# Row normalisation over overlapping full-width windows on rotating PSUM banks, a separate final-output path, and a moved boundary for cached down-projection weight sums

A Trainium2 kernel in Tile, reviewed for correctness before it was run.

## The reference

~~~python
import jax, jax.numpy as jnp
from jax import lax
import numpy as np
D_MODEL = 1024
BATCH = 1
SEQ = 2048
DEPTH = 1
DEC_BATCH = 1
DEC_SEQ = 32
PAST_LEN = 1024
CHUNK = 64
MIX_WIDTH = D_MODEL
SGU_WIDTH = MIX_WIDTH // 2
SGU_GROUPS = 4
SGU_GROUP_DIM = SGU_WIDTH // SGU_GROUPS
SGU_CHUNK = 128
DN_WIDTH = MIX_WIDTH - SGU_WIDTH
DN_HEADS = 4
DN_HEAD_DIM = DN_WIDTH // DN_HEADS
CONV_W = 4
CONV_CH = 3 * DN_WIDTH
D_FF = 4 * D_MODEL
IN_WIDTH = 2 * SGU_WIDTH + CONV_CH + DN_WIDTH + 2 * DN_HEADS
EPS = 1e-6
kernel_name = "hybrid_sgu_gdn_stream_step"
def rmsnorm(x, g):
    xf = x.astype(jnp.float32)
    y = xf * lax.rsqrt(jnp.mean(xf * xf, axis=-1, keepdims=True) + EPS)
    return (y * g.astype(jnp.float32)).astype(x.dtype)
def l2norm(x):
    xf = x.astype(jnp.float32)
    return xf * lax.rsqrt(jnp.sum(xf * xf, axis=-1, keepdims=True) + EPS)
def spatial_gating(u, v, w_s, b_s):
    B, L, _ = u.shape
    P = SGU_CHUNK if L % SGU_CHUNK == 0 else L
    n = L // P
    blk = jnp.arange(P) // CHUNK
    mask = blk[None, :] <= blk[:, None]
    w = jnp.where(mask[None], w_s[:, :P, :P], 0).astype(v.dtype)
    vb = v.reshape(B, n, P, SGU_GROUPS, SGU_GROUP_DIM)
    bias = jnp.swapaxes(b_s[:, :P], 0, 1)[None, None, :, :, None]
    s = jnp.einsum('gpq,bnqgc->bnpgc', w, vb) + bias.astype(v.dtype)
    return u * s.reshape(B, L, SGU_WIDTH)
def causal_conv(x, buf, w):
    L = x.shape[1]
    xp = jnp.concatenate([buf.astype(x.dtype), x], axis=1)
    y = xp[:, 0:L] * w[0]
    for i in range(1, CONV_W):
        y = y + xp[:, i:i + L] * w[i]
    return y, xp[:, -(CONV_W - 1):]
def gated_delta_rule(q, k, v, beta, g, s0):
    B, L, H, Dk = q.shape
    Dv = v.shape[-1]
    C = CHUNK if L % CHUNK == 0 else L
    n = L // C
    def blk(t):
        t = t.reshape((B, n, C, H) + t.shape[3:])
        return jnp.moveaxis(t, 3, 1)
    q, k, v, beta, g = blk(q), blk(k), blk(v), blk(beta), blk(g)
    gc = jnp.cumsum(g, axis=-1)
    diff = gc[..., :, None] - gc[..., None, :]
    idx = jnp.arange(C)
    incl = idx[:, None] >= idx[None, :]
    strict = idx[:, None] > idx[None, :]
    dec_incl = jnp.exp(jnp.where(incl, diff, -jnp.inf))
    dec_strict = jnp.where(strict, dec_incl, 0.0)
    kb = k * beta[..., None]
    a = jnp.einsum('bhnid,bhnjd->bhnij', kb, k) * dec_strict
    lmat = a + jnp.eye(C, dtype=a.dtype)
    rhs = jnp.concatenate([v * beta[..., None], kb * jnp.exp(gc)[..., None]], axis=-1)
    sol = lax.linalg.triangular_solve(lmat, rhs, left_side=True, lower=True, unit_diagonal=True)
    u_c, w_c = sol[..., :Dv], sol[..., Dv:]
    attn = jnp.einsum('bhnid,bhnjd->bhnij', q, k) * dec_incl
    qg = q * jnp.exp(gc)[..., None]
    kg = k * jnp.exp(gc[..., -1:] - gc)[..., None]
    glast = jnp.exp(gc[..., -1])
    xs = (jnp.moveaxis(u_c, 2, 0), jnp.moveaxis(w_c, 2, 0), jnp.moveaxis(attn, 2, 0),
          jnp.moveaxis(qg, 2, 0), jnp.moveaxis(kg, 2, 0), jnp.moveaxis(glast, 2, 0))
    def step(s, inp):
        u_i, w_i, attn_i, qg_i, kg_i, gl_i = inp
        v_new = u_i - jnp.einsum('bhck,bhkv->bhcv', w_i, s)
        o = jnp.einsum('bhck,bhkv->bhcv', qg_i, s) + jnp.einsum('bhij,bhjv->bhiv', attn_i, v_new)
        s = s * gl_i[..., None, None] + jnp.einsum('bhck,bhcv->bhkv', kg_i, v_new)
        return s, o
    s_fin, o = lax.scan(step, s0, xs)
    o = jnp.transpose(o, (1, 0, 3, 2, 4)).reshape(B, L, H, Dv)
    return o, s_fin
def mixer(h, conv_buf, s0, w_in, sgu_norm_g, sgu_w, sgu_b, conv_w, dt_bias, a_log, dn_norm_g, w_out):
    B, L, _ = h.shape
    p = h @ w_in
    o1 = 2 * SGU_WIDTH
    o2 = o1 + CONV_CH
    o3 = o2 + DN_WIDTH
    uv, qkv, z, ab = p[..., :o1], p[..., o1:o2], p[..., o2:o3], p[..., o3:]
    uv = jax.nn.gelu(uv)
    u, v = uv[..., :SGU_WIDTH], uv[..., SGU_WIDTH:]
    v = rmsnorm(v, sgu_norm_g)
    a_out = spatial_gating(u, v, sgu_w, sgu_b)
    qkv, new_buf = causal_conv(qkv, conv_buf, conv_w)
    qkv = jax.nn.silu(qkv).reshape(B, L, 3 * DN_HEADS, DN_HEAD_DIM)
    q = l2norm(qkv[:, :, :DN_HEADS]) * (DN_HEAD_DIM ** -0.5)
    k = l2norm(qkv[:, :, DN_HEADS:2 * DN_HEADS])
    vv = qkv[:, :, 2 * DN_HEADS:].astype(jnp.float32)
    abf = ab.astype(jnp.float32)
    beta = jax.nn.sigmoid(abf[..., :DN_HEADS])
    g = -jnp.exp(a_log.astype(jnp.float32)) * jax.nn.softplus(abf[..., DN_HEADS:] + dt_bias.astype(jnp.float32))
    o, s_new = gated_delta_rule(q, k, vv, beta, g, s0.astype(jnp.float32))
    zf = jax.nn.silu(z.astype(jnp.float32)).reshape(B, L, DN_HEADS, DN_HEAD_DIM)
    b_out = (rmsnorm(o, dn_norm_g) * zf).astype(h.dtype).reshape(B, L, DN_WIDTH)
    out = jnp.concatenate([a_out, b_out], axis=-1) @ w_out
    return out, new_buf, s_new, v
def trunk(x, c, conv_state, delta_state, ada_w, ada_b, norm_mix_g, norm_ffn_g, w_in, sgu_norm_g,
          sgu_w, sgu_b, conv_w, dt_bias, a_log, dn_norm_g, w_out, w_up, w_down, final_norm_g):
    convs, deltas, vrows = [], [], []
    cs = jax.nn.silu(c)
    for l in range(DEPTH):
        mod = (cs @ ada_w[l] + ada_b[l])[:, None, :]
        sh1, sc1, gt1, sh2, sc2, gt2 = jnp.split(mod, 6, axis=-1)
        h = rmsnorm(x, norm_mix_g[l]) * (1 + sc1) + sh1
        m, nb, ns, vr = mixer(h, conv_state[l], delta_state[l], w_in[l], sgu_norm_g[l], sgu_w[l], sgu_b[l],
                              conv_w[l], dt_bias[l], a_log[l], dn_norm_g[l], w_out[l])
        x = x + gt1 * m
        h = rmsnorm(x, norm_ffn_g[l]) * (1 + sc2) + sh2
        x = x + gt2 * (jnp.square(jax.nn.relu(h @ w_up[l])) @ w_down[l])
        convs.append(nb)
        deltas.append(ns.astype(x.dtype))
        vrows.append(vr)
    y = rmsnorm(x, final_norm_g)
    return y, jnp.stack(convs), jnp.stack(deltas), jnp.stack(vrows)
def setup_inputs(seed: int = 0) -> dict:
    key = jax.random.key(seed)
    ks = jax.random.split(key, 24)
    f32 = jnp.float32
    nrm = lambda k, s, sc: jax.random.normal(k, s, f32) * sc
    dt = jnp.exp(jax.random.uniform(ks[15], (DEPTH, DN_HEADS), f32, np.log(1e-3), np.log(1e-1)))
    return {
        "x_prompt": nrm(ks[0], (BATCH, SEQ, D_MODEL), 1.0),
        "x_sample": nrm(ks[1], (DEC_BATCH, DEC_SEQ, D_MODEL), 1.0),
        "c_prompt": nrm(ks[2], (BATCH, D_MODEL), 1.0),
        "c_sample": nrm(ks[3], (DEC_BATCH, D_MODEL), 1.0),
        "state_conv": nrm(ks[4], (DEPTH, DEC_BATCH, CONV_W - 1, CONV_CH), 1.0),
        "state_delta": nrm(ks[5], (DEPTH, DEC_BATCH, DN_HEADS, DN_HEAD_DIM, DN_HEAD_DIM), 0.1),
        "ada_w": nrm(ks[6], (DEPTH, D_MODEL, 6 * D_MODEL), D_MODEL ** -0.5),
        "ada_b": nrm(ks[7], (DEPTH, 6 * D_MODEL), 0.02),
        "norm_mix_g": 1.0 + nrm(ks[8], (DEPTH, D_MODEL), 0.02),
        "norm_ffn_g": 1.0 + nrm(ks[9], (DEPTH, D_MODEL), 0.02),
        "w_in": nrm(ks[10], (DEPTH, D_MODEL, IN_WIDTH), D_MODEL ** -0.5),
        "sgu_norm_g": 1.0 + nrm(ks[11], (DEPTH, SGU_WIDTH), 0.02),
        "sgu_w": nrm(ks[12], (DEPTH, SGU_GROUPS, SGU_CHUNK, SGU_CHUNK), SGU_CHUNK ** -0.5),
        "sgu_b": nrm(ks[13], (DEPTH, SGU_GROUPS, SGU_CHUNK), 0.02),
        "conv_w": nrm(ks[14], (DEPTH, CONV_W, CONV_CH), CONV_W ** -0.5),
        "dt_bias": dt + jnp.log(-jnp.expm1(-dt)),
        "a_log": jnp.log(jax.random.uniform(ks[16], (DEPTH, DN_HEADS), f32, 1.0, 16.0)),
        "dn_norm_g": 1.0 + nrm(ks[17], (DEPTH, DN_HEAD_DIM), 0.02),
        "w_out": nrm(ks[18], (DEPTH, MIX_WIDTH, D_MODEL), MIX_WIDTH ** -0.5),
        "w_up": nrm(ks[19], (DEPTH, D_MODEL, D_FF), D_MODEL ** -0.5),
        "w_down": nrm(ks[20], (DEPTH, D_FF, D_MODEL), D_FF ** -0.5),
        "final_norm_g": 1.0 + nrm(ks[21], (D_MODEL,), 0.02),
    }
def reference(x_prompt, x_sample, c_prompt, c_sample, state_conv, state_delta, ada_w, ada_b, norm_mix_g,
              norm_ffn_g, w_in, sgu_norm_g, sgu_w, sgu_b, conv_w, dt_bias, a_log, dn_norm_g, w_out, w_up,
              w_down, final_norm_g):
    conv0 = jnp.zeros((DEPTH, x_prompt.shape[0], CONV_W - 1, CONV_CH), x_prompt.dtype)
    delta0 = jnp.zeros((DEPTH, x_prompt.shape[0], DN_HEADS, DN_HEAD_DIM, DN_HEAD_DIM), jnp.float32)
    y_prompt, prompt_conv, prompt_delta, _ = trunk(
        x_prompt, c_prompt, conv0, delta0, ada_w, ada_b, norm_mix_g, norm_ffn_g, w_in, sgu_norm_g,
        sgu_w, sgu_b, conv_w, dt_bias, a_log, dn_norm_g, w_out, w_up, w_down, final_norm_g)
    y_sample, sample_conv, sample_delta, sample_sgu_v = trunk(
        x_sample, c_sample, state_conv, state_delta, ada_w, ada_b, norm_mix_g, norm_ffn_g, w_in, sgu_norm_g,
        sgu_w, sgu_b, conv_w, dt_bias, a_log, dn_norm_g, w_out, w_up, w_down, final_norm_g)
    return (y_prompt, y_sample, prompt_conv, prompt_delta, sample_conv, sample_delta, sample_sgu_v)
_drawn_inputs = setup_inputs
def setup_inputs(seed=0):
    import zlib
    import numpy as np
    out = dict(_drawn_inputs(seed))
    spreads = {}
    factors = {'norm_ffn_g': 3.59, 'sgu_b': 7.951, 'dn_norm_g': 8.0, 'final_norm_g': 2.803}
    for name, (base, spread) in spreads.items():
        noise = np.random.default_rng([zlib.crc32(name.encode()), seed]).standard_normal(out[name].shape)
        drawn = base * np.exp(spread * noise) if base else spread * noise
        out[name] = __import__('jax').numpy.asarray(drawn.astype(out[name].dtype))
    for name, factor in factors.items():
        out[name] = (out[name] * factor).astype(out[name].dtype)
    return out
~~~

## The kernel before

This version passed the check below.

Parts that the change does not touch are left out, as marked.

~~~python
import heapq
import numpy as np
import concourse.bass as bass
import concourse.tile as tile
from concourse import mybir
F32 = mybir.dt.float32
F32R = mybir.dt.float32r
AF = mybir.ActivationFunctionType
ALU = mybir.AluOpType
ET = mybir.EngineType
PSUM = bass.MemoryType.PSUM
DRAM = bass.MemoryType.DRAM
P = 128
D = 1024
KT = 8
NP_ = 2048
NS = 32
T = NP_ + NS
H = 4
EPS = 1e-6
NEG = -1.0e30
GROUPS = [[(0, 512), (512, 512)], [(0, 400), (400, 400), (800, 256)]]
T0 = [0, 1024]
TW = [1024, 1056]
CHUNKS = [list(range(0, 8)), list(range(8, 17))]
WZ = 260
G = 260
NB = T // (2 * G)
SETTLE = 6
SLABW = 8 * WZ
NC_ = 17
SLOT = 1056
HALF = 528
NSLOT = 28
PE, DVE, ACT, POOL, DMA, NONE = range(6)
TABLES = {AF.Silu: "silu", AF.Gelu_apprx_tanh: "gelu", AF.Exp: "exp", AF.Ln: "ln"}
DMA_LATENCY = 3500
SPARE = 400
ROW_SPARE = 1200
LATENCY = {(PE, DVE): 230, (PE, ACT): 230, (PE, POOL): 230, (DVE, PE): 380, (DVE, DVE): 130, (DVE, ACT): 160,
           (DVE, POOL): 190, (DVE, DMA): 150, (ACT, PE): 370, (ACT, DVE): 175, (ACT, ACT): 180, (ACT, POOL): 210,
           (ACT, DMA): 150, (POOL, PE): 390, (POOL, DVE): 100, (POOL, ACT): 130, (POOL, POOL): 130, (POOL, DMA): 100}
PORT = 100
CHAIN, INV, LOCAL, EVAC, GEMM, IDLE = range(6)
ORDER = [list(range(10)), [0, 2, 3, 4, 5, 6, 7, 1, 8, 9]]
# ... lines 46 to 86 left out
class View:
# ... lines 88 to 106 left out
    def re(self, pat, **k):
# ... lines 108 to 128 left out
        return self.step("rearrange", np.broadcast_to(np.uint8(0), shape), self.reg, pat, **k)
    def bc(self, shape):
        return self.step("broadcast_to", np.broadcast_to(np.uint8(0), shape), self.reg, list(shape))
    def pbc(self, n):
# ... lines 133 to 143 left out
class Op:
    __slots__ = ("eng", "cost", "lat", "fn", "npred", "succ", "prio", "table", "port", "ready", "start", "spare")
    def __init__(self, eng, cost, lat, fn, prio, table):
        self.eng, self.cost, self.lat, self.fn, self.prio, self.table = eng, cost, lat, fn, prio, table
        self.npred, self.succ, self.ready, self.start = 0, [], 0.0, 0.0
        self.spare = SPARE if eng == PE and prio == GEMM else 0.0
class Program:
    def __init__(self):
        self.ops = []
        self.prio = EVAC
    def at(self, prio):
        prog = self
        class At:
# ... lines 157 to 160 left out
        return At()
    def op(self, eng, cost, fn, outs, ins, lat=0.0, table=None, after=()):
        i = len(self.ops)
        preds = set(after)
# ... lines 165 to 179 left out
    def schedule(self):
# ... lines 181 to 191 left out
        def release(i, t):
# ... lines 193 to 195 left out
            else:
                heapq.heappush(wait[o.eng], (t, i))
        def finish(i, start, end):
            o = ops[i]
            o.start = start
# ... lines 201 to 215 left out
        while True:
            best = None
            for e in range(5):
# ... lines 219 to 224 left out
                if wait[e]:
                    at, i = wait[e][0]
                    at = max(free[e], at, shared if ops[i].port else 0.0)
                    t = at if t is None else min(t, at)
# ... lines 229 to 258 left out
class Kern:
    def __init__(self, tc, i, o):
        self.tc, self.nc, self.i, self.o = tc, tc.nc, i, o
        self.p = Program()
    def act(self, out, in_, func, scale=None, bias=None, accum=None):
        nc = self.nc
        c = (52 if in_.whole else 94) + 0.833 * out.n
# ... lines 266 to 274 left out
    def tt(self, out, a, b, op, eng=DVE):
# ... lines 276 to 283 left out
        self.p.op(eng, c, lambda: e.tensor_tensor(out=R(out), in0=R(a), in1=R(b), op=op), [out], [a, b])
    def stt(self, out, a, s, b, op0, op1):
        nc = self.nc
        c = 68 + 1.042 * out.n + (62 if isinstance(s, View) else 0)
        self.p.op(DVE, c, lambda: nc.vector.scalar_tensor_tensor(out=R(out), in0=R(a), scalar=R(s), in1=R(b), op0=op0, op1=op1),
                  [out], [a, s, b])
    def ts(self, out, a, s1, op0, s2=None, op1=None, eng=DVE):
        kw = {} if op1 is None else {"op1": op1}
        c = 68 + (1.042 if a.whole else 0.521) * out.n + 62 * sum(isinstance(s, View) for s in (s1, s2))
# ... lines 293 to 310 left out
    def dma(self, out, in_, n=None):
# ... lines 312 to 315 left out
        self.p.op(DMA, max(500, x), lambda: nc.sync.dma_start(out=R(out), in_=R(in_)), [out], [in_], lat=DMA_LATENCY + min(0, x - 500))
    def mms(self, calls, cost):
        nc = self.nc
        def fn():
            for out, l, r, kw in calls:
                nc.tensor.matmul(R(out), R(l), R(r), **kw)
        shape = (calls[0][1].shape[0], calls[0][1].n)
        self.p.op(PE, cost, fn, [c[0] for c in calls], [x for c in calls for x in c[1:3]], table=shape)
    def mm(self, out, lhsT, rhs, cost=None, start=True, stop=True, **kw):
        c = cost or 9 + 4 * rhs.n / 2.4
        self.mms([(out, lhsT, rhs, dict(start=start, stop=stop, **kw))], c)
    def tr(self, out, in_, ident):
        nc = self.nc
        self.p.op(PE, 114, lambda: nc.tensor.transpose(R(out), R(in_), R(ident)), [out], [in_, ident])
# ... lines 330 to 332 left out
    def sbuf(self, name, shape, dtype=F32):
        t = self.per.tile(list(shape), dtype, name=name)
        return Mem(int(np.prod(shape[1:]))).view(0, shape, lambda: t)
    def dram(self, name, shape, dtype=F32):
        t = self.dr.tile(list(shape), dtype, name=name)
        return Mem(int(np.prod(shape[1:])), shape[0]).view(0, shape, lambda: t)
    def slot(self, s, lo, shape):
        n = int(np.prod(shape[1:]))
        assert lo + n <= SLOT, (s, lo, shape)
# ... lines 342 to 350 left out
    def era(self, s, dtype):
        box = self.slots[s]
        def fn():
            box["t"] = self.slp.tile([P, SLOT], dtype, tag=f"s{s}", name=f"s{s}")
        self.p.op(NONE, 0.0, fn, [box["m"].view(0, (P, SLOT), None)], [])
    def bank(self, tag):
# ... lines 357 to 360 left out
        def fn():
            cell["t"] = self.psp.tile([P, 512], F32, tag=f"b{b}", name=f"{tag}{b}")
# ... lines 363 to 375 left out
    def slab(self, src, n):
# ... lines 377 to 379 left out
        def fn():
            cell["h"] = self.slabs.tile([P, SLABW], F32R, tag=f"wh{k}", name="wh")
            cell["l"] = self.slabs.tile([P, SLABW], F32R, tag=f"wl{k}", name="wl")
# ... lines 383 to 408 left out
    def run(self):
        tc, nc = self.tc, self.nc
        engines = {ET.PE, ET.DVE, ET.Activation, ET.Pool, ET.SP}
        with (
            tc.tile_pool(name="per", bufs=1) as self.per,
            tc.tile_pool(name="slabs", bufs=1, reuse_waits="tile") as self.slabs,
            tc.tile_pool(name="slots", bufs=1, reuse_waits="tile") as self.slp,
            tc.tile_pool(name="dram", bufs=1, space=DRAM) as self.dr,
            tc.tile_pool(name="ps", bufs=1, space=PSUM) as self.psp,
# ... lines 418 to 425 left out
    def setup(self):
# ... lines 427 to 462 left out
        rg("td", [(9, 576)], (P, 9, 32))
        self.TZ = self.slot(10, 0, (P, 8, 64))
        self.z1 = self.slot(10, 512, (P, 8, 32))
        self.xacc = self.slot(11, 0, (P, 512))
        rg("of", [(11, 512), (11, 768)], (P, 2, P))
        rg("bo", [(12, 0), (12, 256)], (P, 256))
# ... lines 469 to 471 left out
        rg("vn", [(13, 512), (13, 640)], (P, P))
        sl = self.slot
        self.S = [sl(13, 768, (P, P)), sl(13, 896, (P, P)), sl(14, 0, (P, P)), sl(14, 128, (P, P))]
        self.Ss = sl(14, 256, (P, P))
        self.triu = sl(14, 384, (P, P))
        self.mask = sl(14, 512, (P, P))
        for n, ring in enumerate(("sml", "smc", "smv")):
            rg(ring, [(14, 640 + 48 * n + 16 * e) for e in range(3)], (P, 16))
        self.wsT = sl(15, 0, (P, H, P))
# ... lines 481 to 501 left out
        rg("yo", hv(20), (P, 512))
        self.row = sl(24, 0, (P, SLOT))
        rg("ada", [(s, 0) for s in range(4)], (P, 1024))
        self.raws += [sl(6, 0, (P, SLABW // 2))]
        rg("adr", [(0, 0), (1, 0), (2, 0), (7, 0)], (P, 1024))
        self.arow = sl(13, 0, (P, 512))
        dt = self.dram
        self.kq_d = [dt(f"kq_d{h}", [P, 2, T]) for h in range(H)]
        self.v_d = [dt(f"v_d{h}", [P, T]) for h in range(H)]
        self.z_d = [dt(f"z_d{h}", [P, T]) for h in range(H)]
        self.gc_d = [dt(f"gc_d{f}", [H * 9, P]) for f in range(2)]
        self.pk_d = [[dt(f"pk_d{h}_{b}", [P, 3, 256]) for b in range(9)] for h in range(H)]
        self.us_d = [[dt(f"us_d{h}_{f}", [P, 1024 + NS]) for f in range(2)] for h in range(H)]
        self.h1_d = [dt(f"h1_d{k}", [P, TW[1]]) for k in range(KT)]
        self.nd_d = [[dt(f"nd_d{h}_{f}", [64 + 2 * f, 256]) for f in range(2)] for h in range(H)]
        self.ud_d = [dt(f"ud_d{e}", [9, 4, 1024]) for e in range(2)]
        self.nud = 0
        self.s_d = dt("s_d", [P, H, T])
        self.mix_d = [[dt(f"mix_d{f}_{k}", [P, TW[f]]) for k in range(KT)] for f in range(2)]
        self.x2_d = [dt(f"x2_d{k}", [P, T]) for k in range(KT)]
        self.r2_d = dt("r2_d", [P, T])
        self.th_d = [[dt(f"th_d{e}_{i}", [P, 4, G]) for i in range(7)] for e in range(2)]
        self.su_d = [[[dt(f"su_d{s}_{i}{e}", [P, 512]) for e in range(2)] for i in range(4)] for s in range(16)]
        self.sd_d = [[dt(f"sd_d{u}_{i}", [P, 512]) for i in range(4)] for u in range(16)]
        self.ssq = [None, None]
    def startup(self):
        i, c = self.i, self.dma
        c(self.craw, i["cT"])
        self.act(self.cs, self.craw, AF.Silu)
        self.fill(self.ones, 1.0, DVE)
        self.fill(self.mhalf, -0.5, DVE)
        xr = [[8, 9, 10, 11], [4, 5, 7, 12]]
        x = [[self.slot(s, lo, (P, 512)) for s in xr[g] for lo in (0, HALF)] for g in range(2)]
        load = lambda g: [c(x[g][k], self.x_src(0)(k, 512 * g, 512)) for k in range(KT)]
        row = [self.row[:, 512 * g : 512 * g + 512] for g in range(2)]
        def stats(g):
            acc = row[g]
            self.act(acc, x[g][0], AF.Square)
            for k in range(1, KT):
                sq = self.half("E")
                self.act(sq, x[g][k], AF.Square)
                self.tt(acc, acc, sq, ALU.add, DVE if g == 0 or k % 2 else POOL)
            self.rms_row([acc], 512, acc)
        load(0)
        k1 = self.slot(13, 512, (P, 248))
        c(k1, i["k1"])
        self.adab = k1[:, :96].re("p (j k q) -> p j k q", j=6, k=KT)
        self.cp(self.nrm, k1[:, 96:120].re("p (n k) -> p n k", n=3))
        self.cp(self.ident, k1[:, 120:248])
        stats(0)
        self.sq = self.slab_list()
        self.sn = self.slab(*self.sq.pop(0))
        z = [self.next_slab(), self.sn]
        ps = [self.bank("C") for _ in range(2)]
        for e in range(2):
            self.fill(ps[e], 0.0, DVE)
        zs = [self.bank(t) for t in "gggL"]
        for k in range(KT):
            self.ada_first(k, ps[k % 2])
            self.h_tile(0, 0, k, x[0][k], row[0], self.a1, 0)
            for h in range(H):
                self.gemm_k(zs[h][:, :512], *z[h // 2], h % 2, 0, 0, k)
# ... lines 564 to 567 left out
        for k in range(KT):
            self.h_tile(0, 1, k, x[1][k], row[1], self.a1, 0)
        self.next_slab()
        self.consts()
    def consts(self):
        i = self.i
        ld = lambda v, src: self.dma(v, src, 4 * int(np.prod(v.shape)))
        bc = lambda v, n: self.dma(v, i[n].partition_broadcast(P))
        with self.p.at(GEMM):
            ld(self.wsT, i["wsT"])
            self.fill(self.wsT[64:128, :, 0:64], 0.0)
            bc(self.sgub, "sgub")
            bc(self.sgug, "sgug")
            ld(self.triu, i["triu"])
            ld(self.mask, i["mask"])
            ld(self.convw, i["convw"])
            ld(self.sconv, i["sconv"])
            ld(self.dngc, i["dngc"])
            bc(self.dtb, "dtb")
            bc(self.alog, "alog")
            for h in range(H):
                self.fill(self.S[h], 0.0)
            self.fill(self.halo, 0.0)
            self.fill(self.ab, 0.0)
            zero = self.slot(4, 0, (P, 1024))[:36]
            self.fill(zero, 0.0)
            for d in self.ud_d:
                self.dma(d.re("c a x -> (c a) x"), zero)
            self.fill(self.z0, 0.0)
    def ada_first(self, f, ps):
        ws = []
        for e in range(2):
            w = self.new("ada")
            self.dma(w, self.i["ada0"][f, :, 1024 * e : 1024 * e + 1024])
            ws.append(w)
        for e in range(2):
            self.mms([(ps[32 * s : 32 * s + 2, :256], self.cs[:, 4 * e + s, :], ws[e][:, 256 * s : 256 * s + 256],
                       dict(start=(e == 0), stop=(e == 1), tile_position=(0, 32 * s), skip_group_check=True))
                      for s in range(4)], 480)
        ar = self.arow[:, 256 * (f % 2) : 256 * (f % 2) + 256]
        self.act(ar, ps[:, :256], AF.Copy)
        for e in range(2):
            self.tr(ps[:, 256 + 128 * e : 384 + 128 * e], ar[:, 128 * e : 128 * e + 128], self.ident)
        m = self.modc[:, 0:2, f]
        for s in range(4):
            part = ps[:, 256:512].re("p (e s r) -> p e s r", e=2, s=4)[:, :, s, 0:2]
            self.tt(m, part, self.adab[:, 0:2, f] if s == 0 else m, ALU.add)
        self.ts(self.a1[:, f], m[:, 1], 1.0, ALU.add, self.nrm[:, 0, f : f + 1], ALU.mult)
    def ada(self, j, tag, bank):
        ps = self.bank(bank)
        self.fill(ps, 0.0, DVE)
        for k2 in range(0, KT, 2):
            calls = []
            for k in (k2, k2 + 1):
                ws = []
                for e in range(2):
                    w = self.new(tag)
                    self.dma(w, self.i["adaw"][j - 1, k, :, 1024 * e : 1024 * e + 1024])
                    ws.append(w)
                calls += [(ps[32 * s : 32 * s + 2, :], self.cs[:, k, :], ws[s // 2][:, 512 * (s % 2) : 512 * (s % 2) + 512],
                           dict(start=(k == 0), stop=(k == KT - 1), tile_position=(0, 32 * s), skip_group_check=True))
                          for s in range(4)]
            self.mms(calls, 1750)
        self.act(self.arow, ps, AF.Copy)
        pt = self.bank(bank)
        for b in range(4):
            self.tr(pt[:, 128 * b : 128 * b + 128], self.arow[:, 128 * b : 128 * b + 128], self.ident)
        sel = pt.re("p (b s r) -> p b s r", b=4, s=4)[:, :, :, 0:2]
        v = lambda t: t[:, 2 * j : 2 * j + 2].re("p e (f b) q -> p b (e f) q", f=2)
        for b in range(4):
            self.tt(v(self.modc)[:, b], sel[:, b], v(self.adab)[:, b], ALU.add)
    def scale_col(self, out, kind, n):
        for q in range(2):
            self.stt(out[:, :, q], self.modc[:, kind, :, q], 1.0, self.nrm[:, n, :], ALU.add, ALU.mult)
    def rms_row(self, acc, w, out, spare=0.0):
        ps = self.bank("M")
        calls = []
        for e in range(0, w, P):
            n = min(P, w - e)
            for b, a in enumerate(acc):
                calls.append((ps[:n, e // P : e // P + 1], a[:, e : e + n], self.ones[:, 0:1],
                              dict(start=(b == 0), stop=(b == len(acc) - 1))))
        self.mms(calls, 100 + 110 * len(calls))
        self.p.ops[-1].spare = spare
        r = self.rcol[0]
        self.rcol.append(self.rcol.pop(0))
        full, rest = w // P, w % P
        parts = [(P, slice(0, full))] + ([(rest, slice(full, full + 1))] if rest else [])
        for n, c in parts:
            self.ts(r[:n, c], ps[:n, c], 1.0 / D, ALU.mult, EPS, ALU.add)
            self.tt(r[:n, c], r[:n, c], self.mhalf[:n, c], ALU.pow, POOL)
        pr = self.bank("M")
        for e in range(0, w, P):
            n = min(P, w - e)
            self.tr(pr[:, e : e + n], r[:n, e // P : e // P + 1].bc((n, P)), self.ident[:n, :n])
        if out is None:
            return pr[:, :w]
        self.act(out, pr[:, :w], AF.Copy)
        return out
    def rsqrt_small(self, r, m):
        p, n = m.shape
        self.tt(r, m, self.mhalf[:p, :n], ALU.pow, POOL)
    def x_src(self, hf):
        return lambda k, o, w: self.i["xT"][k, :, T0[hf] + o : T0[hf] + o + w]
    def x_stats(self, hf):
        for g, (o, w) in enumerate(GROUPS[hf]):
            acc = self.xacc[:, :w]
            for k in range(KT):
                x = self.half("E", w)
                self.dma(x, self.x_src(hf)(k, o, w))
                if k == 0:
                    self.act(acc, x, AF.Square)
                else:
                    self.act(x, x, AF.Square)
                    self.tt(acc, acc, x, ALU.add, POOL)
            self.rms_row([acc], w, acc, ROW_SPARE)
            for k in range(KT):
                x = self.half("E", w)
                self.dma(x, self.x_src(hf)(k, o, w))
                self.h_value(hf, g, k, x, acc, self.a1, 0)
                self.dma(self.h1_d[k][:, o : o + w], x)
    def h_tile(self, hf, g, k, x, r, a, kind):
# ... lines 690 to 693 left out
    def split(self, bh, bl, x, eng=DVE):
        self.act(bh, x, AF.Copy)
        self.tt(bl, x, bh.f32(), ALU.subtract, eng)
    def h_value(self, hf, g, k, x, r, a, kind):
        self.tt(x, x, r, ALU.mult, POOL if k % 3 == 2 else DVE)
        for so, sw, q in segs(hf, g):
            s = slice(so, so + sw)
            c, b = a[:, k, q : q + 1], self.modc[:, kind, k, q : q + 1]
            if k % 4 == 1 and not kind:
                self.ts(x[:, s], x[:, s], c, ALU.mult, b, ALU.add, POOL)
            elif kind or k % 4 == 3:
                self.act(x[:, s], x[:, s], AF.Identity, scale=c, bias=b)
            else:
                self.ts(x[:, s], x[:, s], c, ALU.mult, b, ALU.add)
    def h_group(self, hf, g, src, r, a, kind):
        o, w = GROUPS[hf][g]
# ... lines 710 to 720 left out
    def mixers(self):
        for hf in range(2):
            self.v_stage(hf)
            with self.p.at(CHAIN):
                self.gates(hf)
            fm = ["k0", "q0", "v0", "k1", "q1", "v1", "k2", "q2", "v2", "k3", "q3", "v3"]
            have, due = 0, []
            for s in ORDER[hf][:8]:
# ... lines 729 to 731 left out
                for m in range(2):
                    if s < 2:
                        for g in range(1 - hf, len(GROUPS[hf])):
                            self.z_out(hf, g, 2 * s + m, self.gemm(hf, g, wh, wl, m))
                        have += 1
# ... lines 737 to 914 left out
    def delta_local(self, hf, h, nb):
# ... lines 916 to 929 left out
        for b, cl in self.batches(hf):
            n = len(cl)
            t0, w = self.chunk(cl[0])
            W = n * w
# ... lines 934 to 982 left out
    def delta_inv(self, hf, h, nb):
# ... lines 984 to 986 left out
        M = nb[:, :1024].re("p (c i) -> p c i", c=8)
# ... lines 988 to 1071 left out
    def delta_chain(self, hf, h):
        c0 = CHUNKS[hf][0]
        nch = len(CHUNKS[hf])
        S = self.S[h]
        bat = self.batches(hf)
        def load(b, cl):
            n = len(cl)
            t0, w = self.chunk(cl[0])
            W = n * w
# ... lines 1081 to 1092 left out
        for bi in range(len(bat)):
# ... lines 1094 to 1096 left out
            if n == 1:
                self.dma(self.o["dp"][h], S)
                S = self.Ss
# ... lines 1100 to 1131 left out
    def delta_out(self, hf, h, cl, of, so, f, t1):
        n = len(cl)
        t0, w = self.chunk(cl[0])
        W = n * w
# ... lines 1136 to 1195 left out
    def h2_values(self, b):
# ... lines 1197 to 1200 left out
        for k in range(4):
# ... lines 1202 to 1215 left out
            self.tt(t1, b12, b11, ALU.subtract)
            put(2, t1)
            self.tt(b12, b22, b12, ALU.subtract)
            put(3, b12)
            put(4, b21)
            put(5, b22)
            t2 = self.new("fe")
            self.tt(t2, b22, t1, ALU.subtract)
            put(1, t2)
            self.tt(t1, b21, t2, ALU.subtract)
            put(6, t1)
    def h2_load(self, b):
        for i in range(7):
# ... lines 1229 to 1232 left out
    def turn(self, ring):
        x = ring.pop(0)
        ring.append(x)
        return x
    def raw(self, ring, src):
# ... lines 1238 to 1244 left out
    def up_weights(self, b, s):
# ... lines 1246 to 1252 left out
        def sum_(i, x):
            if b == 0:
                hl = self.operand(self.uw, x)
                for e in range(2):
                    self.dma(self.su_d[s][i][e], hl[e].f32())
            else:
                hl = self.turn(self.uw)
                for e in range(2):
                    self.dma(hl[e].f32(), self.su_d[s][i][e])
            out.append(hl)
        plain = lambda q, x: out.append(self.operand(self.uw, x if b == 0 else self.raw(self.uraw, quad(q))))
        if b:
            s1 = s2 = s3 = s4 = a11 = a12 = a22 = None
        plain(0, a11)
        sum_(1, s2)
        sum_(0, s1)
        if b == 0:
            s3 = self.turn(self.uraw) if len(self.uraw) > 6 else a11
            self.tt(s3, a11, a21, ALU.subtract, POOL)
        sum_(2, s3)
        if b == 0:
            s4 = s2
            self.tt(s4, a12, s2, ALU.subtract, POOL)
        sum_(3, s4)
        plain(1, a12)
        plain(3, a22)
        return out
    def down_weights(self, b, u):
        quad = lambda q: self.i["w_d"][u, q]
        if self.plain(b, u // 2):
            a = [self.raw(self.draw, quad(q)) for q in range(4)]
            out = [self.operand(self.dw, x) for x in a]
            if b == 0 and u % 2 == 0:
                a11, a12, a21, a22 = a
                for i, (o, x, y, op) in enumerate(((a22, a21, a22, ALU.add), (a21, a11, a21, ALU.subtract),
                                                   (a11, a22, a11, ALU.subtract), (a12, a12, a11, ALU.subtract))):
                    self.tt(o, x, y, op, POOL)
                    self.dma(self.sd_d[u][(0, 2, 1, 3)[i]], o)
            return out
        return self.down_sums(b, u)
    def down_sums(self, b, u):
        quad = lambda q: self.i["w_d"][u, q]
        get = lambda x: self.raw(self.draw, x)
        sd = self.sd_d[u]
        if b == 1 and u % 2:
            a11, a12, a21, a22 = (get(quad(q)) for q in range(4))
            s1, s2 = (self.turn(self.draw) for _ in range(2))
            self.tt(s1, a21, a22, ALU.add, POOL)
            self.dma(sd[0], s1)
            self.tt(a21, a11, a21, ALU.subtract, POOL)
            self.dma(sd[2], a21)
            self.tt(s2, s1, a11, ALU.subtract, POOL)
            self.dma(sd[1], s2)
            for x in (a11, a21, s2, a12, s1, a22):
                yield self.operand(self.dw, x)
            self.tt(a12, a12, s2, ALU.subtract, POOL)
            self.dma(sd[3], a12)
            yield self.operand(self.dw, a12)
        else:
            for x in (quad(0), sd[2], sd[1], quad(1), sd[0], quad(3), sd[3]):
                yield self.operand(self.dw, get(x))
    def plain(self, b, q):
        return b == 0 or (b, q) == (NB - 1, 7)
    def feed_forward(self):
        sl = self.slot
        cell = {}
        def fn():
            for k in range(2):
                cell[k] = [self.slabs.tile([P, SLABW], F32R, tag=f"w{x}{k}", name=f"w{x}") for x in "hl"]
        view = lambda k, e: self.wmem[k][e].view(0, (P, SLABW), lambda: cell[k][e])
        wv = [[view(k, e) for e in range(2)] for k in range(2)]
        self.p.op(NONE, 0.0, fn, [v for w in wv for v in w], [])
        self.uw = [tuple(wv[k][e][:, 512 * j : 512 * j + 512] for e in range(2)) for k in (self.nslab % 2, (self.nslab + 1) % 2) for j in range(4)]
        for s in (3, 4, 5, 8, 9, 10, 11, 17, 18, 19, 20, 24, 27):
            self.era(s, F32R)
        at = lambda n: slice(G * (n // 7), G * (n // 7) + G)
        self.hp = [[(self.BH[n % 7][:, at(n)], self.BL[n % 7][:, at(n)]) for n in range(4 * i, 4 * i + 4)] for i in range(7)]
        piece = lambda v, e: v[:, G * e : G * e + G]
        pairs = [(self.BH[7], self.BL[7])] + [(sl(x, 0, (P, SLOT)), sl(y, 0, (P, SLOT))) for x, y in ((17, 18), (19, 20))]
        pairs = [(piece(x, e), piece(y, e)) for x, y in pairs for e in range(4)]
        pairs += [(piece(x, e), piece(x, e + 2)) for x in (sl(s, 0, (P, SLOT)) for s in (11, 24, 2)) for e in range(2)]
        self.rp8, self.rpa, self.rpb = pairs[:16], pairs[10:], pairs[:10]
        two = lambda s: [sl(s, 512 * e, (P, 512)) for e in range(2)]
        self.dw = [(x, y) for s, t in ((4, 5), (8, 9), (10, 3)) for x, y in zip(two(s), two(t))]
        self.uw.append(tuple(two(27)))
        self.uraw = two(0) + two(1) + two(2)
        self.draw = [self.raw1[0][:, 512 * e : 512 * e + 512] for e in range(2)] + two(21)
        self.acc = [[sl(12 + m // 2, G * (2 * (m % 2) + g), (P, G)) for g in range(2)] for m in range(KT)]
        self.fbanks = list(range(8))
        self.h2_load(0)
        def up(b, s, ops):
            self.ffn_up(b, s, self.up_weights(b, s), ops)
            if (b, s) == (0, 15):
# ... lines 1346 to 1351 left out
        for b in range(NB):
# ... lines 1353 to 1355 left out
            for q in range(8):
# ... lines 1357 to 1360 left out
                then = {}
                for u, _ in enumerate(self.ffn_down8(b, q, ops) if self.plain(b, q) else self.ffn_down(b, q, ops)):
                    if q < 7 and u < 2:
                        up(b, 2 * q + 2 + u, then)
                ops = then
    def take(self):
        b = self.fbanks.pop(0)
        self.banks["f"] = [b]
        return b, self.bank("f")[:, :G]
    def give(self, *banks):
        self.fbanks += [b for b, _ in banks]
    def ffn_up(self, b, s, w, ops):
        e = s % 2
        def product(n, i, ps, start):
            for k in range(4):
                c = slice(128 * k, 128 * k + 128)
                with self.p.at(GEMM):
                    self.mm3(ps[1], w[n][0][:, c], w[n][1][:, c], *self.hp[i][k], start and k == 0, k == 3, skip_group_check=True)
        def place(m, g):
            if self.plain(b, s // 2):
                return self.new("fk")
            return self.new("fr") if e else self.keep[g][m]
        def finish(m, g, t, src=None):
            self.act(t, t if src is None else src, AF.Relu)
            self.act(t, t, AF.Square)
            self.hidden(b, s, m, g, t, ops)
        if s == 0:
            self.keep = [[self.new("fk") for _ in range(2)] for _ in range(2)]
        W = self.take()
        product(0, 0, W, True)
        p1 = self.new("fp")
        self.act(p1, W[1], AF.Copy)
        Z = self.take()
        product(1, 1, Z, True)
# ... lines 1395 to 1397 left out
        X = self.take()
# ... lines 1399 to 1401 left out
        Y = self.take()
# ... lines 1403 to 1419 left out
    def hidden(self, b, s, m, g, t, ops):
        def put(name, x):
            ring = self.rp8 if b == 0 else self.rpb if s % 2 else self.rpa
            ops.setdefault(name, {})[m] = self.operand(ring, x)
# ... lines 1424 to 1459 left out
    def ffn_down(self, b, q, ops):
# ... lines 1461 to 1478 left out
        for u in range(2):
# ... lines 1480 to 1484 left out
            hi = [m + 4 for m in lo]
            B2 = [self.take() for _ in lo]
            product("T3", B2, True, w[u])
            add(B2, hi, 1, True)
            product("T2", B1[u], False, w[u])
            add(B1[u], hi, 0, True)
            B3 = [self.take() for _ in lo]
            product("B21", B3, True, w[u])
            add(B3, lo, 0, last=True)
            self.give(*B3)
            product("T1", B1[u], False, w[u])
            add(B1[u], hi, 1, last=True)
            product("T4", B2, False, w[u])
            add(B2, hi, 0, last=True)
            self.give(*B2)
            product("B22", B1[u], False, w[u])
            add(B1[u], lo, 1, True, True)
            self.give(*B1[u])
            yield
# ... lines 1504 to 1506 left out
    def ffn_down8(self, b, q, ops):
        w = {}
        for g, u in ((0, 0), (0, 1), (1, 0), (1, 1)) if b else ((0, 0), (1, 0), (0, 1), (1, 1)):
            if u not in w:
                w[u] = self.down_weights(b, 2 * q + u)
            for i in range(2):
                for j in range(2):
                    m = 4 * i + 2 * u + j
                    ps = self.take()
                    for e in range(2):
                        wh, wl = w[u][2 * i + e]
                        for k in range(2):
                            c = slice(256 * k + 128 * j, 256 * k + 128 * j + 128)
                            with self.p.at(GEMM):
                                self.mm3(ps[1], wh[:, c], wl[:, c], *ops[(e, g)][k], e == k == 0, e == k == 1)
                    self.add(b, q, m, g, ps[1], True)
                    self.give(ps)
                    if q == 7:
# ... lines 1525 to 1529 left out
        if b:
            yield
    def square(self, b, m, g):
        end = (b, g) == (NB - 1, 1)
        a = self.acc[m][g]
        if self.ssq[g] is None or self.ssq[g][0] != b:
            sa = self.new("fs")
            self.ssq[g] = [b, sa]
            self.act(sa, a, AF.Square)
            return
        x = self.new("fp" if end and m == 7 else "fx")
        self.act(x, a, AF.Square)
        sa = self.ssq[g][1]
        if end and m in (6, 7):
            self.ssq[g].append(x)
        else:
            self.tt(sa, sa, x, ALU.add, DVE if end else POOL)
    def final(self, b, g, sq):
        t0 = 2 * G * b + G * g
        end = (b, g) == (NB - 1, 1)
        r = self.rms_row(sq, G, None if end else sq[0], 0.0 if end else ROW_SPARE)
        for m in range(KT):
            a, n = self.acc[m][g], self.nrm[:, 2, m : m + 1]
            with self.p.at(GEMM):
                if end:
                    if m % 2 == 0:
                        y = self.slot(6 + m // 4, 2 * G * (m // 2 % 2), (P, 2, G))
                    self.stt(y[:, m % 2], a, n, r, ALU.mult, ALU.mult)
                    if m % 2:
                        self.dma(self.o["yT"][m - 1 : m + 1, :, t0 : t0 + G].rearrange("m p t -> p m t"), y)
                    continue
                if m % 2 == 0 and (b < NB - 1 or m < 6):
                    self.tt(a, a, r, ALU.mult, POOL)
                    self.act(a, a, AF.Copy, scale=n)
                else:
                    self.stt(a, a, n, r, ALU.mult, ALU.mult)
                with self.p.at(LOCAL):
                    self.dma(self.o["yT"][m, :, t0 : t0 + G], a)
def layout(x_prompt, x_sample, c_prompt, c_sample, state_conv, state_delta, ada_w, ada_b, norm_mix_g, norm_ffn_g,
           w_in, sgu_norm_g, sgu_w, sgu_b, conv_w, dt_bias, a_log, dn_norm_g, w_out, w_up, w_down, final_norm_g):
    ac = np.ascontiguousarray
    a = {}
    a["xT"] = np.concatenate([x_prompt[0], x_sample[0]], 0).T.reshape(KT, P, T)
    a["cT"] = np.stack([c_prompt[0], c_sample[0]], -1).reshape(KT, P, 2).transpose(1, 0, 2)
    a["ada0"] = ada_w[0][:, :2048].reshape(KT, P, 2, KT, P).transpose(3, 1, 0, 2, 4).reshape(KT, P, 2048)
    a["adaw"] = ada_w[0][:, 2048:].reshape(KT, P, 2, 2048).transpose(2, 0, 1, 3)
    col = lambda v: v.reshape(-1, P).T
    norms = [col(g) for g in (norm_mix_g[0], norm_ffn_g[0], final_norm_g)]
    a["k1"] = np.concatenate([np.repeat(col(ada_b[0]), 2, 1)] + norms + [np.eye(P, dtype=np.float32)], 1)
    w = w_in[0]
    u, v, q, k, vv, z, ab = (w[:, s:e] for s, e in (
        (0, 512), (512, 1024), (1024, 1536), (1536, 2048), (2048, 2560), (2560, 3072), (3072, 3080)))
    lay = lambda m: m.reshape(KT, P, -1).transpose(1, 0, 2).reshape(P, -1)
    a["w_v"] = np.stack([lay(np.concatenate([v[:, 256 * s : 256 * s + 256], ab[:, 4 * s : 4 * s + 4]], 1)) for s in range(2)])
    hd = lambda m, h: m[:, 128 * h : 128 * h + 128]
    cols = [hd(z, h) for h in range(H)] + [hd(m, h) for h in range(H) for m in (k, q, vv)] + [hd(u, g) for g in range(4)]
    a["w_b"] = np.stack([lay(np.concatenate(cols[2 * s : 2 * s + 2], 1)) for s in range(10)])
    a["w_o"] = np.stack([lay(w_out[0][:, 256 * s : 256 * s + 256]) for s in range(4)])
    a["w_u"] = w_up[0].reshape(2, 4, P, 16, 2, P).transpose(3, 4, 0, 2, 1, 5).reshape(16, 4, P, 512)
    a["w_d"] = w_down[0].reshape(8, 2, 2, P, 2, 2, 2, P).transpose(0, 5, 4, 1, 3, 2, 6, 7).reshape(16, 4, P, 512)
# ... lines 1590 to 1597 left out
    a["s0"] = state_delta[0, 0]
    a["triu"] = np.triu(np.ones((P, P), np.float32))
    a["mask"] = np.where(np.triu(np.ones((P, P), bool)), 0.0, NEG).astype(np.float32)
    a["eye16"] = np.eye(16, dtype=np.float32).reshape(-1)
    return {n: ac(t) for n, t in a.items()}
OUTS = {"yT": (KT, P, T), "conv": (2, P, 12, 3), "dp": (H, P, P), "ds": (H, P, P), "sv": (NS, 512)}
def unlayout(r):
    ac = np.ascontiguousarray
    y = r["yT"].reshape(D, T).T
    cv = [ac(r["conv"][q].transpose(2, 1, 0).reshape(1, 1, 3, 1536)) for q in range(2)]
    return (ac(y[:NP_])[None], ac(y[NP_:])[None], cv[0], r["dp"][None, None], cv[1], r["ds"][None, None], r["sv"][None, None])
# ... lines 1609 to 1611 left out
def kernel(**inputs):
# ... lines 1613 to 1616 left out
    aps = {n: nc.dram_tensor(n, a.shape, mybir.dt.from_np(a.dtype), kind="ExternalInput").ap() for n, a in arrays.items()}
    aps.update({n: nc.dram_tensor(n, s, F32, kind="ExternalOutput").ap() for n, s in OUTS.items()})
    with tile.TileContext(nc) as tc:
        body(tc, **aps)
    r = run_bass_kernel_spmd(nc, [arrays], core_ids=[0])
    return unlayout({n: np.asarray(r.results[0][n]) for n in OUTS})
~~~

## The change

The change makes `rms_row` work in windows of 128 tokens only, letting the last window overlap its neighbour, so that one vector instruction and one Pool instruction serve the whole row. It issues the column-sum matmuls one accumulator at a time, so that early accumulators are summed before the late ones are ready, and it takes rotating feed-forward banks for them. The last output group gets its own `final_end`, which applies the norm weight before the row factor arrives and divides the rest over ScalarE, VectorE and Pool. Weight sums for odd `u` above 8 move from block 1 to block 0, and the two slab allocations are separated.

~~~diff
--- before.py
+++ after.py
@@ -523,8 +523,9 @@
         self.th_d = [[dt(f"th_d{e}_{i}", [P, 4, G]) for i in range(7)] for e in range(2)]
         self.su_d = [[[dt(f"su_d{s}_{i}{e}", [P, 512]) for e in range(2)] for i in range(4)] for s in range(16)]
         self.sd_d = [[dt(f"sd_d{u}_{i}", [P, 512]) for i in range(4)] for u in range(16)]
         self.ssq = [None, None]
+        self.fbanks = None
     def startup(self):
         i, c = self.i, self.dma
         c(self.craw, i["cT"])
         self.act(self.cs, self.craw, AF.Silu)
@@ -639,32 +640,35 @@
     def scale_col(self, out, kind, n):
         for q in range(2):
             self.stt(out[:, :, q], self.modc[:, kind, :, q], 1.0, self.nrm[:, n, :], ALU.add, ALU.mult)
     def rms_row(self, acc, w, out, spare=0.0):
-        ps = self.bank("M")
-        calls = []
-        for e in range(0, w, P):
-            n = min(P, w - e)
-            for b, a in enumerate(acc):
-                calls.append((ps[:n, e // P : e // P + 1], a[:, e : e + n], self.ones[:, 0:1],
-                              dict(start=(b == 0), stop=(b == len(acc) - 1))))
-        self.mms(calls, 100 + 110 * len(calls))
-        self.p.ops[-1].spare = spare
+        at = list(range(0, w - P + 1, P))
+        if w % P:
+            at.append(w - P)
+        ps = self.row_bank()
+        for b, a in enumerate(acc):
+            calls = [(ps[:, j : j + 1], a[:, e : e + P], self.ones[:, 0:1], dict(start=(b == 0), stop=(b == len(acc) - 1), skip_group_check=True))
+                     for j, e in enumerate(at)]
+            self.mms(calls, 100 + 110 * len(calls))
+            self.p.ops[-1].spare = spare
         r = self.rcol[0]
         self.rcol.append(self.rcol.pop(0))
-        full, rest = w // P, w % P
-        parts = [(P, slice(0, full))] + ([(rest, slice(full, full + 1))] if rest else [])
-        for n, c in parts:
-            self.ts(r[:n, c], ps[:n, c], 1.0 / D, ALU.mult, EPS, ALU.add)
-            self.tt(r[:n, c], r[:n, c], self.mhalf[:n, c], ALU.pow, POOL)
-        pr = self.bank("M")
-        for e in range(0, w, P):
-            n = min(P, w - e)
-            self.tr(pr[:, e : e + n], r[:n, e // P : e // P + 1].bc((n, P)), self.ident[:n, :n])
+        n = len(at)
+        self.ts(r[:, :n], ps[:, :n], 1.0 / D, ALU.mult, EPS, ALU.add)
+        self.tt(r[:, :n], r[:, :n], self.mhalf[:, :n], ALU.pow, POOL)
+        pr = self.row_bank()
+        for j, e in enumerate(at):
+            self.tr(pr[:, e : e + P], r[:, j : j + 1].bc((P, P)), self.ident)
         if out is None:
             return pr[:, :w]
         self.act(out, pr[:, :w], AF.Copy)
         return out
+    def row_bank(self):
+        if self.fbanks is None:
+            return self.bank("M")
+        b, ps = self.take()
+        self.fbanks.append(b)
+        return ps
     def rsqrt_small(self, r, m):
         p, n = m.shape
         self.tt(r, m, self.mhalf[:p, :n], ALU.pow, POOL)
     def x_src(self, hf):
@@ -1281,9 +1285,9 @@
         quad = lambda q: self.i["w_d"][u, q]
         if self.plain(b, u // 2):
             a = [self.raw(self.draw, quad(q)) for q in range(4)]
             out = [self.operand(self.dw, x) for x in a]
-            if b == 0 and u % 2 == 0:
+            if b == 0 and (u % 2 == 0 or u > 8):
                 a11, a12, a21, a22 = a
                 for i, (o, x, y, op) in enumerate(((a22, a21, a22, ALU.add), (a21, a11, a21, ALU.subtract),
                                                    (a11, a22, a11, ALU.subtract), (a12, a12, a11, ALU.subtract))):
                     self.tt(o, x, y, op, POOL)
@@ -1293,9 +1297,9 @@
     def down_sums(self, b, u):
         quad = lambda q: self.i["w_d"][u, q]
         get = lambda x: self.raw(self.draw, x)
         sd = self.sd_d[u]
-        if b == 1 and u % 2:
+        if b == 1 and u % 2 and u < 8:
             a11, a12, a21, a22 = (get(quad(q)) for q in range(4))
             s1, s2 = (self.turn(self.draw) for _ in range(2))
             self.tt(s1, a21, a22, ALU.add, POOL)
             self.dma(sd[0], s1)
@@ -1315,14 +1319,14 @@
         return b == 0 or (b, q) == (NB - 1, 7)
     def feed_forward(self):
         sl = self.slot
         cell = {}
-        def fn():
-            for k in range(2):
-                cell[k] = [self.slabs.tile([P, SLABW], F32R, tag=f"w{x}{k}", name=f"w{x}") for x in "hl"]
+        def fn(k):
+            cell[k] = [self.slabs.tile([P, SLABW], F32R, tag=f"w{x}{k}", name=f"w{x}") for x in "hl"]
         view = lambda k, e: self.wmem[k][e].view(0, (P, SLABW), lambda: cell[k][e])
         wv = [[view(k, e) for e in range(2)] for k in range(2)]
-        self.p.op(NONE, 0.0, fn, [v for w in wv for v in w], [])
+        for k in range(2):
+            self.p.op(NONE, 0.0, lambda k=k: fn(k), wv[k], [])
         self.uw = [tuple(wv[k][e][:, 512 * j : 512 * j + 512] for e in range(2)) for k in (self.nslab % 2, (self.nslab + 1) % 2) for j in range(4)]
         for s in (3, 4, 5, 8, 9, 10, 11, 17, 18, 19, 20, 24, 27):
             self.era(s, F32R)
         at = lambda n: slice(G * (n // 7), G * (n // 7) + G)
@@ -1547,25 +1551,35 @@
     def final(self, b, g, sq):
         t0 = 2 * G * b + G * g
         end = (b, g) == (NB - 1, 1)
         r = self.rms_row(sq, G, None if end else sq[0], 0.0 if end else ROW_SPARE)
+        if end:
+            return self.final_end(t0, r)
         for m in range(KT):
             a, n = self.acc[m][g], self.nrm[:, 2, m : m + 1]
             with self.p.at(GEMM):
-                if end:
-                    if m % 2 == 0:
-                        y = self.slot(6 + m // 4, 2 * G * (m // 2 % 2), (P, 2, G))
-                    self.stt(y[:, m % 2], a, n, r, ALU.mult, ALU.mult)
-                    if m % 2:
-                        self.dma(self.o["yT"][m - 1 : m + 1, :, t0 : t0 + G].rearrange("m p t -> p m t"), y)
-                    continue
                 if m % 2 == 0 and (b < NB - 1 or m < 6):
                     self.tt(a, a, r, ALU.mult, POOL)
                     self.act(a, a, AF.Copy, scale=n)
                 else:
                     self.stt(a, a, n, r, ALU.mult, ALU.mult)
                 with self.p.at(LOCAL):
                     self.dma(self.o["yT"][m, :, t0 : t0 + G], a)
+    def final_end(self, t0, r):
+        y = [self.slot(6 + m // 2, 2 * G * (m % 2), (P, 2, G)) for m in range(4)]
+        put = lambda m: self.dma(self.o["yT"][2 * m : 2 * m + 2, :, t0 : t0 + G].rearrange("m p t -> p m t"), y[m])
+        row = self.new("fr")
+        with self.p.at(GEMM):
+            for m in range(KT):
+                self.act(y[m // 2][:, m % 2], self.acc[m][1], AF.Copy, scale=self.nrm[:, 2, m : m + 1])
+        self.act(row, r, AF.Copy)
+        for m in (0, 1):
+            self.tt(y[0][:, m], y[0][:, m], row, ALU.mult, POOL)
+        for m in (1, 2, 3):
+            for e in range(2):
+                self.tt(y[m][:, e], y[m][:, e], r, ALU.mult)
+            put(m)
+        put(0)
 def layout(x_prompt, x_sample, c_prompt, c_sample, state_conv, state_delta, ada_w, ada_b, norm_mix_g, norm_ffn_g,
            w_in, sgu_norm_g, sgu_w, sgu_b, conv_w, dt_bias, a_log, dn_norm_g, w_out, w_up, w_down, final_norm_g):
     ac = np.ascontiguousarray
     a = {}
~~~

## The check

The check is the build for the chip, then a run in the instruction-level simulator with its race detector on. The run must end, and the outputs must be finite and agree with the reference within bounds. The ways it can end:

A. it passes
B. a data race: two accesses to the same memory (SBUF, PSUM or DRAM) that nothing orders, a PSUM bank conflict among them
C. a semaphore race: a wait that different increments can meet, or an increment or clear that is not ordered with a wait and can change what the wait sees
D. deadlock or hang: instructions wait on each other for ever, whether the build finds the cycle, the simulator stops, or the run times out
E. NaN or inf turns up in an output or on the way
F. wrong values: finite, but they differ from the reference by more than the check allows
G. a read of memory that was never written or still holds another tile's data, or an access out of bounds
H. the build refuses the kernel: no space, an operand or instruction that the hardware rules do not allow, or a check of the builder such as low-precision accumulation
I. the chip stops the program with an error

## The review, before the run

**Window arithmetic.** The widths in view are 512, 400, 256 and G = 260. For 400, `at` is 0, 128, 256, 272; for 260 it is 0, 128, 132. No width is below 128, so `w - P` is never negative. The column count stays at 2, 3 or 4, as in the old code. All 128 partitions of `ps[:, :n]` are written before `self.ts` reads them. Overlapping transposes into `pr` write equal values in PE order when the sums are right.

**Banks.** `row_bank` returns the old "M" bank until `feed_forward` sets `fbanks`. After that it pops a free bank and appends it at once. The next taker gets a new tile of that tag, ordered by the program's memory tracking and by Tile. `take` gives 260 columns, and the last transpose ends at 132 + 128 = 260. The `final` calls are left out; they likely come after `give`, so the list is not empty.

**Accumulation flags in `rms_row`.** The loop used to be window outside, accumulator inside, so each column finished its group before the next `start`. It is now `for b, a in enumerate(acc)` outside and windows inside, with `start=(b == 0)` on every column and `skip_group_check=True`.

All columns lie in one bank and cover all four quadrants. The Trainium skill's PSUM page says a starting matmul clears the written-bits of the whole 2 KiB bank on the quadrants it touches, not only of its own columns. With one accumulator this is harmless.

The last group has three. `square` does `self.ssq[g].append(x)` for m = 6 and 7 when `end`, so the list is `[sa, x6, x7]`, where `sa` holds m = 0..5. The call site is omitted, but the old loop and `sq[0]` fit this list. Tracing G = 260:

- b = 0: column 0 starts. Column 1 starts and clears column 0's bit. Column 2 starts and clears column 1's. Only column 2's bit is left set.
- b = 1: columns 0 and 1 find clear bits and overwrite `sa` with `x6`. Column 2 adds.
- b = 2: all three columns add `x7`.

Columns 0 and 1 therefore hold only `x6 + x7`, about a quarter of the sum of squares, and the inverse root is about twice too large. The last transpose covers columns 132..259 with the right factor, so group tokens 0..131 are wrong. With t0 = 3·520 + 260 = 1820 these are prompt tokens 1820..1951. That is 132 of 2048 rows of `y_prompt` at about double size, finite but far from the reference. The sample tokens at 2048..2079 fall in the good column. The group check that could object to interleaved starts is switched off.

**`final_end`.** Slots 6 and 7 hold four [P, 2, G] views ending at 1040 ≤ 1056, the same bytes as before. The VectorE multiplies have one PSUM operand, `r`. Pool uses the SBUF copy `row`, so it never touches PSUM. Every `put(m)` follows both of its multiplies through tracked views. `AF.Copy` with a per-partition scale was already in use.

**Down weights.** Block 0 is always `plain`, so `down_weights(0, u)` runs for every u. Even u and u = 9, 11, 13, 15 are stored there; u = 1, 3, 5, 7 are still computed in block 1 by `u % 2 and u < 8`. No sum is read before it is stored. The index order (0, 2, 1, 3) matches S1 = a21 + a22, a11 − a21, S1 − a11 and a12 − S2 in `down_sums`. The in-place sums follow the `operand` splits in program order.

**Slab allocation.** `lambda k=k: fn(k)` binds each index, and both ops declare their own `wv[k]` as outputs. The tags and tile count are unchanged.

**Least trusted place:** the `start=(b == 0)` matmuls in `rms_row` when `acc` has more than one entry. The simulator follows the written-bits, so it should show the lost partial sums. The remaining doubt is in the omitted call site.

Chances: A 0.14, B 0.02, C 0.01, D 0.03, E 0.01, F 0.73, G 0.03, H 0.02, I 0.01.

Forecast: F

## The result

The version gave wrong values.

~~~text
output 0 (1, 2048, 1024): relative error 2.499e-01 (under 2e-2 is asked for); farthest at (0, 1931, 612): 62.01252746582031 for 30.627609252929688
output 1 (1, 32, 1024): relative error 2.876e-06 (under 2e-2 is asked for); farthest at (0, 16, 67): -4.205312252044678 for -4.2053937911987305
output 2 (1, 1, 3, 1536): relative error 5.482e-07 (under 2e-2 is asked for); farthest at (0, 0, 0, 965): 1.4520015716552734 for 1.4519987106323242
output 3 (1, 1, 4, 128, 128): relative error 2.920e-06 (under 2e-2 is asked for); farthest at (0, 0, 3, 38, 67): 0.4544057548046112 for 0.45439958572387695
output 4 (1, 1, 3, 1536): relative error 5.896e-07 (under 2e-2 is asked for); farthest at (0, 0, 2, 240): -1.6069859266281128 for -1.6069823503494263
output 5 (1, 1, 4, 128, 128): relative error 2.939e-06 (under 2e-2 is asked for); farthest at (0, 0, 3, 27, 82): 0.4533967077732086 for 0.4533933699131012
output 6 (1, 1, 32, 512): relative error 7.260e-07 (under 2e-2 is asked for); farthest at (0, 0, 26, 285): 5.292013645172119 for 5.291993618011475
~~~

## The repair

A later version passed the same check. Against the failing version:

~~~diff
--- before.py
+++ after.py
@@ -640,19 +640,19 @@
     def scale_col(self, out, kind, n):
         for q in range(2):
             self.stt(out[:, :, q], self.modc[:, kind, :, q], 1.0, self.nrm[:, n, :], ALU.add, ALU.mult)
     def rms_row(self, acc, w, out, spare=0.0):
         at = list(range(0, w - P + 1, P))
         if w % P:
             at.append(w - P)
         ps = self.row_bank()
         for b, a in enumerate(acc):
-            calls = [(ps[:, j : j + 1], a[:, e : e + P], self.ones[:, 0:1], dict(start=(b == 0), stop=(b == len(acc) - 1), skip_group_check=True))
+            calls = [(ps[:, j : j + 1], a[:, e : e + P], self.ones[:, 0:1], dict(start=(b == 0 and j == 0), stop=(b == len(acc) - 1), skip_group_check=True))
                      for j, e in enumerate(at)]
             self.mms(calls, 100 + 110 * len(calls))
             self.p.ops[-1].spare = spare
         r = self.rcol[0]
         self.rcol.append(self.rcol.pop(0))
         n = len(at)
         self.ts(r[:, :n], ps[:, :n], 1.0 / D, ALU.mult, EPS, ALU.add)
         self.tt(r[:, :n], r[:, :n], self.mhalf[:, :n], ALU.pow, POOL)
         pr = self.row_bank()
~~~

## Why

**The fault.** The new `rms_row` runs `for b, a in enumerate(acc)` outside and the windows inside. It puts `start=(b == 0)` on every column of one bank. With more than one accumulator, several accumulation groups are then open at once in the same bank and quadrants, and each opens with a start.

The Trainium skill's PSUM page states that a starting matmul clears the written-bits of the whole 2 KiB bank on the quadrants it writes, while the data stays. A later matmul without start adds where the bit is set and overwrites where it is clear.

In the last group, `square` appends two extra squares (`self.ssq[g].append(x)` for m 6 and 7). After the block number the list therefore holds `sa`, `x6`, `x7`, where `sa` holds six of the eight terms. For G = 260 the windows begin at 0, 128 and 132.

- With b = 0, each of the three starts clears the bits set by the one before. Only column 2 keeps its bit.
- With b = 1, columns 0 and 1 overwrite `sa` with `x6`. Column 2 adds.
- With b = 2, all three columns add `x7`.

Columns 0 and 1 end with about 2/8 of the sum, so the inverse root is about twice too large. The last transpose overwrites positions 132 to 259 with the right factor, so positions 0 to 131 stay wrong. NB is 4, so t0 = 3·520 + 260 = 1820, and the wrong tokens are 1820 to 1951.

**The message.** The farthest element is token 1931, inside that span. Its ratio 62.0125 / 30.6276 is 2.025, so about 0.244 of the sum remained. That fits the loss of `sa`; losing one of eight terms would give about 1.07.

If the relative error is a ratio of norms, 132 doubled rows of 2048 give √(132/2048) = 0.254, against 2.499e-01 reported. The sample tokens sit at positions 228 to 259, in the good column, and output 1 is right to 2.876e-06.

**The repair.** It changes one term: `start=(b == 0 and j == 0)`. The first matmul writes all 128 partitions, so it clears the bits of the whole bank in all four quadrants. Columns 1 and 2 find clear bits and overwrite; every later accumulator finds set bits and adds. This cures the sums and silences nothing. `skip_group_check=True` stays as it was.

The overlapping windows, `row_bank`, `final_end`, the `u > 8` and `u < 8` conditions and the split slab allocation are untouched in the passing version, so none of them was the cause. Calls with one accumulator were unharmed, because nothing was added after the starts.

**Not settled.** The call that passes the list to `final` is left out, so its order is inferred from `square`, `sq[0]` and the ratio. Only one element of one wrong row is printed; the extent of the span rests on the arithmetic. Whether the group check would have refused the interleaved starts had it been left on is not run.

## On a chip

Yes, the chip would give the same kind of wrong rows and raise no error. This rests on the Trainium skill's PSUM page, which reports as measured on trn2 that a second starting matmul in a bank and quadrant makes the first group's next matmul overwrite its partial sum; this kernel itself was not run on a chip.

## The review in hindsight

The review was right, and the deciding step was to read the start flag against the whole bank instead of one column: "Column 1 starts and clears column 0's bit." It also asked which caller passes more than one accumulator and found `self.ssq[g].append(x)` in `square`. Without that, the flag pattern looks harmless, since every call with one accumulator is correct.

Counting the windows for 260 gave predictions that could be tested. Tokens 1820 to 1951 at about double size contain the reported token 1931 with its ratio of 2.02. The sample tokens were predicted to be good, and output 1 agrees.

It kept its remaining doubt on the omitted call site, which was a link that the printed code did not show. The other parts of the change that it cleared all stand unchanged in the version that passed.

## What to carry to other kernels

When a loop over accumulators and a loop over output columns are exchanged, check the start flags again: a start clears the written-bits of the whole bank on the quadrants it touches. With several groups open in one bank and the same quadrants, only the first matmul issued there may start; the others rely on their cleared bits to overwrite, so check too that the groups use different columns and that the first matmul covers every quadrant they write. Trace the case with the most accumulators, since a single accumulator hides the fault, and count the bits by hand where a group check is skipped.
